# A change to a kernel

A Trainium2 kernel in raw Bass. Each change is traced through the code before it is run; then its result is given, and at the end why.

## The inputs

From the reference program:

~~~python
D_MODEL = 1024
BATCH = 1
SEQ = 256
DEPTH = 2
HEAD_DIM = 64
N_Q_HEADS = 8
N_KV_HEADS = 2
GQA_GROUP = N_Q_HEADS // N_KV_HEADS
ATTN_WIDTH = N_Q_HEADS * HEAD_DIM
KV_WIDTH = N_KV_HEADS * HEAD_DIM
WINDOW = 128
BLOCK = 128
CONV_WIDTH = D_MODEL - ATTN_WIDTH
CONV_KERNEL = 31
IN_PROJ_WIDTH = ATTN_WIDTH + 2 * KV_WIDTH + 2 * CONV_WIDTH
D_FF_DENSE = 2816
N_EXPERTS = 8
TOP_K = 2
D_FF_EXPERT = 3584
N_DENSE = (DEPTH + 1) // 2
N_MOE = DEPTH // 2
NORM_EPS = 1e-6
kernel_name = "hybrid_swa_sink_conformer_moe"
_drawn_inputs = setup_inputs
def setup_inputs(seed: int = 0) -> dict:
    key = jax.random.key(seed)
    ks = jax.random.split(key, 24)
    f32 = jnp.float32
    nrm = lambda k, shape, scale: jax.random.normal(k, shape, f32) * scale
    return {
        "x": nrm(ks[0], (BATCH, SEQ, D_MODEL), 1.0),
        "attn_norm_g": 1.0 + nrm(ks[1], (DEPTH, D_MODEL), 0.02),
        "w_in": nrm(ks[2], (DEPTH, D_MODEL, IN_PROJ_WIDTH), D_MODEL ** -0.5),
        "q_norm_g": 1.0 + nrm(ks[3], (DEPTH, HEAD_DIM), 0.02),
        "k_norm_g": 1.0 + nrm(ks[4], (DEPTH, HEAD_DIM), 0.02),
        "sinks": nrm(ks[5], (DEPTH, N_Q_HEADS), 0.5),
        "conv_w": nrm(ks[6], (DEPTH, CONV_KERNEL, CONV_WIDTH), CONV_KERNEL ** -0.5),
        "conv_b": nrm(ks[7], (DEPTH, CONV_WIDTH), 0.02),
        "conv_ln_g": 1.0 + nrm(ks[8], (DEPTH, CONV_WIDTH), 0.02),
        "conv_ln_b": nrm(ks[9], (DEPTH, CONV_WIDTH), 0.02),
        "w_out": nrm(ks[10], (DEPTH, D_MODEL, D_MODEL), D_MODEL ** -0.5),
        "ffn_norm_g": 1.0 + nrm(ks[11], (DEPTH, D_MODEL), 0.02),
        "dense_w_gate": nrm(ks[12], (N_DENSE, D_MODEL, D_FF_DENSE), D_MODEL ** -0.5),
        "dense_w_up": nrm(ks[13], (N_DENSE, D_MODEL, D_FF_DENSE), D_MODEL ** -0.5),
        "dense_w_down": nrm(ks[14], (N_DENSE, D_FF_DENSE, D_MODEL), D_FF_DENSE ** -0.5),
        "w_router": nrm(ks[15], (N_MOE, D_MODEL, N_EXPERTS), D_MODEL ** -0.5),
        "moe_w_gate": nrm(ks[16], (N_MOE, N_EXPERTS, D_MODEL, D_FF_EXPERT), D_MODEL ** -0.5),
        "moe_w_up": nrm(ks[17], (N_MOE, N_EXPERTS, D_MODEL, D_FF_EXPERT), D_MODEL ** -0.5),
        "moe_w_down": nrm(ks[18], (N_MOE, N_EXPERTS, D_FF_EXPERT, D_MODEL), D_FF_EXPERT ** -0.5),
    }
def setup_inputs(seed=0):
    import zlib
    import numpy as np
    out = dict(_drawn_inputs(seed))
    spreads = {}
    factors = {'q_norm_g': 3.058, 'k_norm_g': 5.324, 'sinks': 2.879}
    for name, (base, spread) in spreads.items():
        noise = np.random.default_rng([zlib.crc32(name.encode()), seed]).standard_normal(out[name].shape)
        drawn = base * np.exp(spread * noise) if base else spread * noise
        out[name] = __import__('jax').numpy.asarray(drawn.astype(out[name].dtype))
    for name, factor in factors.items():
        out[name] = (out[name] * factor).astype(out[name].dtype)
    return out
~~~

## The kernel

This version passes the check below. Parts that the changes do not touch are left out, as marked.

~~~python
from contextlib import ExitStack
import concourse.bass as bass
from concourse import mybir
F32 = mybir.dt.float32
F32R = mybir.dt.float32r
I32 = mybir.dt.int32
BF16 = mybir.dt.bfloat16
ALU = mybir.AluOpType
ACT = mybir.ActivationFunctionType
AX = mybir.AxisListType
P = 128
WINDOW = 128
# ... lines 13 to 15 left out
TERMS = ((0, 0), (0, 1), (1, 0))
def hybrid_trunk(nc, x, attn_norm_g, w_in, q_norm_g, k_norm_g, sinks, conv_w, conv_b, conv_ln_g,
                 conv_ln_b, w_out, ffn_norm_g, dense_w_gate, dense_w_up, dense_w_down,
                 w_router, moe_w_gate, moe_w_up, moe_w_down, out):
    _, S, D = x.shape
    L, _, IN_W = w_in.shape
    HD = q_norm_g.shape[1]
    NH = sinks.shape[1]
    TAPS, CW = conv_w.shape[1], conv_w.shape[2]
    AW = NH * HD
    KVW = (IN_W - AW - 2 * CW) // 2
    NKV = KVW // HD
    DFF = dense_w_gate.shape[2]
    NE, EFF = moe_w_gate.shape[1], moe_w_gate.shape[3]
    NB = S // P
    KC = D // P
# ... lines 32 to 47 left out
    assert NB == 2 and KC == 8 and CC == 4 and HD == 64 and NKV == 2 and NH == 8 and L == 2
# ... lines 49 to 59 left out
    with ExitStack() as ctx:
        def sb(name, shape, dt=F32):
            return ctx.enter_context(nc.sbuf_tensor(name, shape, dt))
        def sem(name):
            return ctx.enter_context(nc.semaphore(name))
# ... lines 65 to 68 left out
        hT_both = sb("hT_both", [P, 2 * KC * S], F32R)
        cat = [sb("cat_high", [P, KC, S], F32R), sb("cat_low", [P, KC, S], F32R)]
# ... lines 71 to 102 left out
        wr = sb("wr", [P, KC, QUAD])
        gcols = sb("gcols", [P, 2 * L * KC])
# ... lines 105 to 141 left out
        ps = ctx.enter_context(nc.psum_tensor("ps", [P, 8, 512], F32))
# ... lines 143 to 148 left out
        GAIN = (0, L * KC, KC, L * KC + KC)
# ... lines 150 to 157 left out
        ln_sq = h_flat[:, 0:CC * S].rearrange("p (c t) -> p c t", c=CC)
        ln_sd = h_flat[:, D:D + S]
        ln_r = h_flat[:, D + S:D + 2 * S]
        ln_total = [gnorm[:, 0, n * S:(n + 1) * S] for n in range(2)]
        ln_pairs = gnorm[:, 0, 2 * S:4 * S].rearrange("p (c t) -> p c t", c=2)
        k_sq = work_a[:, 0:NB * KVW].rearrange("p (b n) -> p b n", b=NB)
        kdup = work_a[:, 512:1024].rearrange("p (b g r d) -> p b g r d", b=NB, g=NKV, r=2)
        kT = work_a[:, 1024:1536].rearrange("p (g t) -> p g t", g=NKV)
        qT = work_a[:, 2048:3072].rearrange("p (j t) -> p j t", j=HP)
        hT_pair = hT_both[:, :].rearrange("p (k n t) -> p k n t", k=KC, n=2)
        hT = [hT_pair[:, :, n, :] for n in range(2)]
        act_part = [act_both[:, n * 1024:(n + 1) * 1024].rearrange("p (u f) -> p u f", u=2) for n in range(2)]
        hrep = [t[:, 0:4 * SPAN].bitcast(F32).rearrange("p (g s) -> p g s", g=4) for t in (act_both, hT_both)]
        tap_rows = work_b[:, 0:L * P].rearrange("n (l m) -> n l m", l=L)
        VEC = 3 * L * CC
        vec_rows = work_b[0:VEC + 2 * L, L * P:(L + 1) * P]
        gain_rows = work_b[0:2 * L * KC, 3 * P:4 * P]
        wconv = [t[:, b, :].rearrange("p (i g m) -> p i g m", i=TG, g=4) for t in (gnorm, h_td) for b in range(2)]
        pT = work_a[:, :].rearrange("p (m h q) -> p m h q", m=3, h=NH)
        sc1 = work_b[:, :].rearrange("p (h s) -> p h s", h=NH)
        scores = [sc0[:, :, :], sc1]
        onehot = work_b[:, 0:NB * NE * P].rearrange("p (b e c) -> p b e c", b=NB, e=NE)
        hT_plain = work_a[:, 0:KC * S].rearrange("p (k t) -> p k t", k=KC)
        lgT = work_a[:, 2048:2048 + S]
        xrows = sc0[:, :, :].rearrange("p h s -> p (h s)")[:, 0:D]
        fetched_rows = sc0[:, :, :].rearrange("p h s -> p (h s)")[:, 0:D + 8]
        row_rstd = sc0[:, :, :].rearrange("p h s -> p (h s)")[:, 0:S]
        diag = sc0[:, :, :].rearrange("p h s -> p (h s)")[:, S:2 * S].rearrange("p (b t) -> p b t", b=NB)
        y_sb = work_a[:, 0:D]
        silu_t = work_a[:, 2048:2560]
        prod_t = work_a[:, 2560:3072]
        xg = [t.rearrange("p k (r c) -> p k r c", r=2) for t in hT]
        y_part = [hT_both[:, n * D:(n + 1) * D] for n in range(2)]
        x_loaded = [sem("x_loaded0"), sem("x_loaded1")]
        half_projected = sem("half_projected")
        gain_ready = sem("gain_ready")
        second_half_low = sem("second_half_low")
        diag_done = sem("diag_done")
        rstd_spread = sem("rstd_spread")
        rstd_copied = sem("rstd_copied")
        val_scaled = sem("val_scaled")
# ... lines 199 to 204 stand in the diff
        part_landed = [sem(f"part_landed{n}") for n in range(2)]
        half_high_done = sem("half_high_done")
        half_low_done = sem("half_low_done")
        consts_loaded = sem("consts_loaded")
        taps_loaded = sem("taps_loaded")
        sinks_loaded = sem("sinks_loaded")
        gain_rows_loaded = sem("gain_rows_loaded")
        gain_loaded = sem("gain_loaded")
        landed = [sem(f"landed{i}") for i in range(RAW_RING)]
        slot_claimed = sem("slot_claimed")
        w_high_done = sem("w_high_done")
        w_low_done = sem("w_low_done")
        w_used = sem("w_used")
        pool_consts = sem("pool_consts")
        dve_consts = sem("dve_consts")
        prm_turned = sem("prm_turned")
        prm_ready = sem("prm_ready")
        sq_done = sem("sq_done")
        rms_done = sem("rms_done")
        rstd_done = sem("rstd_done")
        h_done = sem("h_done")
        h_turned = sem("h_turned")
        hT_high_done = sem("hT_high_done")
        hT_low_done = sem("hT_low_done")
        sig_done = sem("sig_done")
        glu_done = sem("glu_done")
        first_replicated = sem("first_replicated")
        second_replicated = [sem(f"second_replicated{n}") for n in range(3)]
        SECOND = ((0, 6), (6, 11), (11, 16))
        wconv_built = sem("wconv_built")
        conv_done = sem("conv_done")
        conv_copied = sem("conv_copied")
        qk_sq_done = sem("qk_sq_done")
        v_done = sem("v_done")
        qk_ss_done = sem("qk_ss_done")
        qk_rms_done = sem("qk_rms_done")
        qk_step = sem("qk_step")
        qk_turned = sem("qk_turned")
        qkT_done = sem("qkT_done")
        scored = sem("scored")
        biased = sem("biased")
# ... lines 246 to 351 left out
        def shifted_copy(half, j, g):
            start = 2 * half * PITCH + j
            return (hrep[half][QUAD * j:QUAD * (j + 1), g, :],
# ... lines 355 to 357 left out
        def _(sp):
# ... lines 359 to 364 left out
            def front(l):
                b = S_FRONT[l]
                def channels(half, m):
                    col = (VAL, GATE)[m] + half * CW // 2
                    load(b + CHANNEL_SLOT[half, m], w_in_v[l, :, :, col:col + CW // 2], 8)
# ... lines 370 to 393 left out
            def replicate_second(l):
# ... lines 395 to 397 left out
                for n, (first, end) in enumerate(SECOND):
                    sp.wait_ge(second_replicated[n], 16 * (end - first) * (l + 1))
# ... lines 400 to 402 left out
            def dense_down(s, row):
                load(s, dd_v[:, row:row + 2, :], 2)
            def gate_up(s, e, g, i, per, half=(0, 1)):
                for n in half:
# ... lines 407 to 412 left out
            def expert_steps(s, experts, following, i, per):
                groups = [(e, g) for e in experts for g in range(EG)]
                for n, (e, g) in enumerate(groups):
# ... lines 416 to 421 left out
            def constants():
                for r, v in enumerate((conv_b, conv_ln_g, conv_ln_b)):
                    sp.dma_start(vec_rows[L * CC * r:L * CC * (r + 1), :], v.rearrange("l (c p) -> (l c) p", p=P)).then_inc(consts_loaded, 16)
                for r in range(2):
                    for n, g in enumerate((q_norm_g, k_norm_g)):
                        sp.dma_start(vec_rows[VEC + n * L:VEC + (n + 1) * L, r * HD:(r + 1) * HD], g).then_inc(consts_loaded, 16)
# ... lines 428 to 435 left out
            for f in range(DG - 1):
                dense_gate_up(S_DENSE + 2 + 3 * f, 256 * (f + 1))
                dense_down(S_DENSE + 4 + 3 * f, 2 * f)
            dense_down(S_DENSE + 3 * DG - 1, 2 * (DG - 1))
# ... lines 440 to 448 left out
            for n, (hf, t) in enumerate(((0, 0), (0, 1), (1, 0), (1, 1))):
                sp.wait_ge(combined, 5 + n)
                sp.dma_start(out_v[:, t, hf * 512:(hf + 1) * 512], xr[:, t, hf * 512:(hf + 1) * 512]).then_inc(out_stored, 16)
            sp.wait_ge(out_stored, 16 * 2 * NB)
        @block.gpsimd
        def _(pool):
# ... lines 455 to 485 left out
            def conv(l):
                pool.wait_ge(sq_done, 8 * l + 2)
                pool.wait_ge(hT_low_done, 2 * KC * l + KC)
# ... lines 489 to 556 left out
            def pick(rows, t):
# ... lines 558 to 561 left out
                link(pool.tensor_copy(rows[:, :, :], row_f[:, :, :]))
# ... lines 563 to 567 left out
            pool.tensor_tensor(wr[:, :, 0:NE], wr[:, :, 0:NE], gcols[:, GAIN[3]:GAIN[3] + KC].unsqueeze(2).to_broadcast([P, KC, NE]), ALU.mult).then_inc(router_scaled, 1)
# ... lines 569 to 599 left out
            def fetch_rows(rows, done, fetched):
                for n, (b, r) in enumerate(ROWS):
                    if done + n:
                        pool.wait_ge(combined, done + n)
                    pool.indirect_dma_start(out=xrows[:, :], out_offset=None, in_=y_dram[:, :],
                                            in_offset=bass.IndirectOffsetOnAxis(ap=rows[:, r, b:b + 1], axis=0)).then_inc(fetched, 16)
# ... lines 606 to 616 left out
        def _(act):
            def high(s, i=None, per=0):
                act.wait_ge(landed[s % RAW_RING], at(i, per // RAW_RING * 16, 16 * (s // RAW_RING + 1)))
                if s >= PART_RING:
                    act.wait_ge(w_used, at(i, per, s - PART_RING + 1))
                act.activation(w_part[0][:, s % PART_RING, :], raw[:, s % RAW_RING, :], ACT.Copy).then_inc(w_high_done, 1)
            def turned_high(q, ks):
                for k in ks:
                    act.wait_ge(h_turned, KC // 2 * q + turned_bank(k) + 1)
                    if k % 4 > 1:
                        act.wait_ge(hT_low_done, KC * q + k - 1)
                    act.activation(hT[0][:, k, :], turned(k), ACT.Copy,
                                   scale=gcols[:, GAIN[q] + k:GAIN[q] + k + 1]).then_inc(hT_high_done, 1)
            def opening():
                def high_part(s, n):
                    part = slice(n * SLOT // 4, (n + 1) * SLOT // 4)
# ... lines 633 to 656 left out
            def norm(q, slots, split=True):
# ... lines 658 to 662 left out
                if split:
                    turned_high(q, range(KC // 2))
                if not split:
                    for j in range(2):
                        act.wait_ge(h_turned, KC // 2 * q + j + 1)
# ... lines 668 to 672 left out
                if not split:
                    act.wait_ge(routed, 1)
                    act.activation(lgT, ps[:, 4, 0:S], ACT.Copy).then_inc(lgT_ready, 1)
                    act.wait_ge(h_turned, KC // 2 * q + 3)
# ... lines 677 to 679 left out
                if split:
                    turned_high(q, range(KC // 2, KC))
# ... lines 682 to 685 left out
                for slot in slots:
                    high(slot)
# ... lines 688 to 697 left out
            def front(l):
# ... lines 699 to 707 left out
                def gate(half):
                    act.wait_ge(gate_scaled, 2 * l + half + 1)
                    act.activation(sig[half], sig[half], ACT.Sigmoid).then_inc(sig_done, 1)
# ... lines 711 to 715 left out
                act.wait_ge(w_used, b + Q_SLOT + 2)
# ... lines 717 to 720 left out
                act.wait_ge(w_used, b + KV_SLOT + 1)
# ... lines 722 to 727 left out
                act.activation(qkr[:, :], qkss[:, :], ACT.Sqrt, scale=1.0 / HD, bias=eps_t[:, :]).then_inc(qk_rms_done, 1)
# ... lines 729 to 783 left out
            def act_copy(n, k, i, per_n):
                act.wait_ge(act_turned, at(i, per_n, n + k + 1))
                act.activation(act_part[0][:, k % 2, :], ps[:, 2, :], ACT.Copy).then_inc(act_high_done, 1)
            def expert_steps(s, n, e, experts, following, i, pers):
                per_s, per_n, per_e = pers
                for k in range(experts * EG):
# ... lines 790 to 793 left out
                    first = i is None and k == 0
                    if not first and (not last or i is not None):
                        act_copy(n, k, i, per_n)
                    if not last:
                        high(t + 3, i, per_s)
                        if first:
                            act_copy(n, k, i, per_n)
                        act.wait_ge(w_used, at(i, per_s, t + 2))
# ... lines 802 to 813 left out
                    if i is None and last:
                        for hf in range(2):
                            act.wait_ge(y_half, hf + 1)
                            act.activation(y_part[0][:, hf * 512:(hf + 1) * 512], ps[:, 4 + hf, :], ACT.Copy).then_inc(y_high_done, 1)
                    elif k % EG == EG - 1:
                        x_ = e + k // EG
                        act.wait_ge(w_used, at(i, per_s, t + (2 if last else 6)))
                        act.wait_ge(y_free, at(i, per_e, x_ + 1))
                        act.activation(y_sb, ps[:, 4:6, :].rearrange("p a n -> p (a n)"), ACT.Copy).then_inc(y_copied, 1)
            for n, g in enumerate((attn_norm_g, ffn_norm_g)):
                act.dma_start(gain_rows[n * L * KC:(n + 1) * L * KC, :], g.rearrange("l (k p) -> (l k) p", p=P)).then_inc(gain_rows_loaded, 16)
# ... lines 825 to 837 left out
            act.activation(act_part[0][:, 0, :], prod_t, ACT.Copy).then_inc(act_high_done, 1)
            high(b + 4)
            for f in range(DG - 1):
# ... lines 841 to 847 left out
                act.activation(act_part[0][:, 1 - u, :], prod_t, ACT.Copy).then_inc(act_high_done, 1)
# ... lines 849 to 855 left out
            for n, k in enumerate(BY_BANK):
                act.wait_ge(first_gathered, n // 2 + 1)
                act.activation(xg[0][:, k, 0, :], first_rows(k), ACT.Copy, scale=gcols[:, GAIN[3] + k:GAIN[3] + k + 1]).then_inc(first_high_done, 1)
            act.wait_ge(first_high_done, KC)
# ... lines 860 to 864 left out
            act.wait_ge(w_used, S_MOE + 2)
# ... lines 866 to 869 left out
            def one_pass(e, m):
# ... lines 871 to 874 left out
                act.wait_ge(w_used, at(m, OVER, S_OVER + 2))
# ... lines 876 to 881 left out
        def _(dve):
# ... lines 883 to 891 left out
            def low_half(s, n):
                dve.wait_ge(w_high_done, s + 1)
                part = slice(n * SLOT // 2, (n + 1) * SLOT // 2)
                dve.tensor_tensor(w_part[1][:, s % PART_RING, part], raw[:, s % RAW_RING, part], w_part[0][:, s % PART_RING, part],
                                  ALU.subtract).then_inc((second_half_low, w_low_done)[n], 1)
            def turned_low(q, ks):
                for k in ks:
                    dve.wait_ge(hT_high_done, KC * q + k + 1)
                    dve.scalar_tensor_tensor(out=hT[1][:, k, :], in0=turned(k), scalar=gcols[:, GAIN[q] + k:GAIN[q] + k + 1],
                                             in1=hT[0][:, k, :], op0=ALU.mult, op1=ALU.subtract).then_inc(hT_low_done, 1)
# ... lines 902 to 913 left out
            HALVES = [(b, slice(h * D // 2, (h + 1) * D // 2)) for b in range(NB) for h in range(2)]
            def add_rows(q, n):
                b, cols = HALVES[n]
                if n < 3:
                    dve.wait_ge(half_projected, 3 * (q - 1) + n + 1)
                else:
                    dve.wait_ge(w_used, (S_DENSE, S_FRONT[1], S_MOE)[q - 1])
                y = ps[:, 4 + 2 * b:6 + 2 * b, :].rearrange("p a n -> p (a n)")[:, cols]
                if q == 2:
                    dve.scalar_tensor_tensor(out=xr[:, b, cols], in0=y, scalar=rstd[:, 1, b:b + 1], in1=xr[:, b, cols],
                                             op0=ALU.mult, op1=ALU.add).then_inc(x_added, 1)
                else:
                    dve.tensor_tensor(xr[:, b, cols], xr[:, b, cols], y, ALU.add).then_inc(x_added, 1)
            def opening():
                dve.wait_ge(gain_spread, 1)
                dve.tensor_copy(gcols[:, :], ps[:, 6, 0:2 * L * KC]).then_inc(gain_ready, 1)
                def low_part(s, n):
                    part = slice(n * SLOT // 4, (n + 1) * SLOT // 4)
# ... lines 932 to 945 left out
            def norm(q, s):
# ... lines 947 to 950 left out
                turned_low(q, range(2, KC))
# ... lines 952 to 955 left out
            def norm_for_routing():
# ... lines 957 to 960 left out
                dve.wait_ge(h_turned, KC // 2 * 3 + 4)
# ... lines 962 to 969 left out
            def scale_rows(n):
                for b, cols in HALVES[n:n + 1]:
                    dve.scalar_tensor_tensor(out=h_td[:, b, cols], in0=xr[:, b, cols], scalar=rstd[:, 3, b:b + 1],
                                             in1=gnorm[:, 1, cols], op0=ALU.mult, op1=ALU.mult).then_inc(h_done, 1)
# ... lines 974 to 993 left out
            def front(l):
# ... lines 995 to 1000 left out
                def scale_val(half):
                    dve.wait_ge(w_used, b + CHANNEL_SLOT[half, 0] + 1)
                    dve.wait_ge(rstd_copied, 2 * l + 1)
                    by_row_rstd(hpad[:, 2 * half:2 * half + 2, PAD:PAD + S], ps[:, 4 + half, :].rearrange("p (c t) -> p c t", c=2)).then_inc(val_scaled, 1)
                def scale_gate(half):
                    dve.wait_ge(w_used, b + CHANNEL_SLOT[half, 1] + 1)
                    by_row_rstd(sig[half], ps[:, 6 + half, :].rearrange("p (c t) -> p c t", c=2)).then_inc(gate_scaled, 1)
                def glu(half):
                    dve.wait_ge(val_scaled, 2 * l + half + 1)
                    dve.wait_ge(sig_done, 2 * l + half + 1)
                    dve.tensor_tensor(hpad[:, 2 * half:2 * half + 2, PAD:PAD + S], hpad[:, 2 * half:2 * half + 2, PAD:PAD + S],
                                      sig[half], ALU.mult).then_inc(glu_done, 1)
# ... lines 1013 to 1016 left out
                if l == 0:
# ... lines 1018 to 1020 left out
                    dve.tensor_scalar(qkg[:, 0, :], ps[:, 3, L * P + VEC:L * P + VEC + L], HD ** -0.5, None, ALU.mult).then_inc(prm_ready, 1)
# ... lines 1022 to 1028 left out
                dve.tensor_reduce(qkss_b[:, :, 0:NH], q_sq.rearrange("p b (h d) -> p b h d", d=HD), AX.X, ALU.add).then_inc(qk_ss_done, 1)
                low(b + 7)
                dve.wait_ge(qk_sq_done, 4 * l + 4)
                dve.tensor_reduce(qkss_b[:, :, NH:], k_sq.rearrange("p b (h d) -> p b h d", d=HD), AX.X, ALU.add).then_inc(qk_ss_done, 1)
# ... lines 1033 to 1035 left out
                kr = qkr_b[:, :, NH:].unsqueeze(3).to_broadcast([P, NB, NKV, HD])
                k_ps = ps[:, 2, :].rearrange("p (b m d) -> p b m d", b=NB, d=HD)[:, :, 0:NKV, :]
                for r in range(2):
                    dve.tensor_tensor(kdup[:, :, :, r, :], k_ps, kr, ALU.mult).then_inc(qk_ready, 1)
                dve.tensor_tensor(q_n.rearrange("p b (h d) -> p b h d", d=HD), ps[:, 0:2, :].rearrange("p b (h d) -> p b h d", d=HD),
                                  qkr_b[:, :, 0:NH].unsqueeze(3).to_broadcast([P, NB, NH, HD]), ALU.mult).then_inc(qk_ready, 1)
# ... lines 1042 to 1108 left out
            def first_low():
                for n, k in enumerate(BY_BANK):
# ... lines 1111 to 1113 left out
                dve.wait_ge(first_low_done, KC)
# ... lines 1115 to 1135 left out
            def y_low(hf):
                dve.wait_ge(y_high_done, hf + 1)
                dve.tensor_tensor(y_part[1][:, hf * 512:(hf + 1) * 512], ps[:, 4 + hf, :],
                                  y_part[0][:, hf * 512:(hf + 1) * 512], ALU.subtract).then_inc(y_low_done, 1)
            def add_scattered(hf, b):
                dve.wait_ge(scattered, 2 * hf + b + 1)
                dve.scalar_tensor_tensor(out=xr[:, b, hf * 512:(hf + 1) * 512], in0=ps[:, 2 * hf + b, :], scalar=last_w[:, b:b + 1],
                                         in1=xr[:, b, hf * 512:(hf + 1) * 512], op0=ALU.mult, op1=ALU.add).then_inc(combined, 1)
            def act_low(n, k, i, per_n):
                dve.wait_ge(act_high_done, at(i, per_n, DG + n + k + 1))
                dve.tensor_tensor(act_part[1][:, k % 2, :], ps[:, 2, :], act_part[0][:, k % 2, :], ALU.subtract).then_inc(act_low_done, 1)
            def expert_steps(s, n, e, experts, following, i, pers):
                per_s, per_n, per_e = pers
                for k in range(experts * EG):
# ... lines 1150 to 1153 left out
                    first = i is None and k == 0
                    if first:
# ... lines 1156 to 1169 left out
                    if not first:
# ... lines 1171 to 1175 left out
                    dve.wait_ge(w_used, at(i, per_s, t + 4))
# ... lines 1177 to 1204 left out
            dve.wait_ge(w_used, b + 1)
# ... lines 1206 to 1208 left out
            dve.wait_ge(w_used, b + 2)
# ... lines 1210 to 1212 left out
            dve.tensor_tensor(act_part[1][:, 0, :], prod_t, act_part[0][:, 0, :], ALU.subtract).then_inc(act_low_done, 1)
            low(b + 4)
            for f in range(DG - 1):
                u = f % 2
                t = b + 2 + 3 * f
                dve.wait_ge(w_used, t + 1)
                dve.wait_ge(act_low_done, f + 1)
                both_parts(silu_t, 0).then_inc(gate_taken, 1)
                dve.wait_ge(gate_taken, f + 1)
                by_row_rstd(silu_t.rearrange("p (f t) -> p f t", f=2), silu_t.rearrange("p (f t) -> p f t", f=2)).then_inc(dense_scaled, 1)
                low(t + 3)
                dve.wait_ge(w_used, t + 2)
                both_parts(prod_t, 2).then_inc(up_taken, 1)
                dve.wait_ge(up_taken, f + 1)
# ... lines 1227 to 1230 left out
                dve.tensor_tensor(act_part[1][:, 1 - u, :], prod_t, act_part[0][:, 1 - u, :], ALU.subtract).then_inc(act_low_done, 1)
# ... lines 1232 to 1234 left out
            low(S_MOE)
            norm_for_routing()
            route()
            low(S_MOE + 2)
            first_low()
            low(S_MOE + 3)
            low(S_MOE + 4)
            low(S_MOE + 5)
            dve.wait_ge(w_used, S_MOE + 4)
            dve.wait_ge(silu_done, DG + 1)
            dve.tensor_tensor(prod_t, ps[:, 1, :], silu_t, ALU.mult).then_inc(prod_done, 1)
            n_passes = expert_steps(S_MOE + 4, 0, 0, NE, False, None, (0, 0, 0))
            def one_pass(e, m):
                dve.tensor_scalar(pos[:, :, :], possel[:, :, :], -float(P), None, ALU.add).then_inc(shifted, 1)
                dve.wait_ge(shifted, m + 1)
                for b in range(NB):
                    dve.tensor_tensor(onehot[:, b], iota_c[:, :].unsqueeze(1).to_broadcast([P, NE, P]),
                                      pos[:, b, :].unsqueeze(2).to_broadcast([P, NE, P]), ALU.is_equal).then_inc(onehot_done, 1)
                for j in range(3):
                    low(S_OVER + j, m, OVER)
                gather_low(m, 1, NE)
                low(S_OVER + 3, m, OVER)
                low(S_OVER + 4, m, OVER)
                dve.wait_ge(w_used, at(m, OVER, S_OVER + 4))
                dve.wait_ge(silu_done, at(m, EG, DG + NE * EG + 1))
                dve.tensor_tensor(prod_t, ps[:, 1, :], silu_t, ALU.mult).then_inc(prod_done, 1)
                low(S_OVER + 5, m, OVER)
                expert_steps(S_OVER + 4, NE * EG, NE, 1, False, m, (OVER, EG, 1))
            def late_rows():
                for n in range(2 * NB):
                    combine(n, late_fetched)
            overflow_passes(dve, n_passes, one_pass, late_rows)
        @block.tensor
        def _(pe):
            def mm(out_, lhsT, rhs, start, stop=False):
                return pe.matmul(out_, lhsT, rhs, start=start, stop=stop, skip_group_check=True)
            def terms(out_, tokens, tidx, weights, widx, start, stop, weights_move=True):
                for n, (a, w) in enumerate(TERMS):
                    x_ = tokens[a][tidx]
                    w_ = weights[w][widx]
                    lhsT, rhs = (x_, w_) if weights_move else (w_, x_)
                    last = mm(out_, lhsT, rhs, start and n == 0, stop and n == 2)
                return last
            def slot(s, k, i=None, per=0):
                pe.wait_ge(w_low_done, at(i, per, s + 1))
                return [part_slot(0, s, k), part_slot(1, s, k)]
            def order(j):
                if j == 3:
                    return [(t, k, hf) for t in range(NB) for hf in range(2) for k in range(2)]
                return [(t, k, hf) for k in range(2) for t in range(NB) for hf in range(2)]
            def turn(b, ks):
                for j in ks:
                    for bank in range(2):
                        for k in (4 * j + bank, 4 * j + bank + 2):
                            last = pe.transpose(turned(k)[:, b * P:(b + 1) * P], xr[:, b, k * P:(k + 1) * P], ident[:, :])
                        if b == NB - 1:
                            last.then_inc(h_turned, 1)
            def turn_early(q):
                for n in range(3):
                    pe.wait_ge(x_added, 4 * (q - 1) + n + 1)
                    turn(n // 2, (n % 2,))
            def turn_rest(q):
                pe.wait_ge(x_added, 4 * (q - 1) + 4)
                turn(1, (1,))
            def spread_rstd(q):
                pe.wait_ge(diag_done, NB * (q + 1))
                for b in range(NB):
                    last = mm(ps[:, 7 if q == 1 else 2, b * P:(b + 1) * P], ones[:, :], diag[:, b, :], True, True)
                last.then_inc(rstd_spread, 1)
            def first_slots(q, s, outs):
                for m in range(2):
                    w = [part_slot(n, s + m, 8) for n in range(2)]
                    for ks in (range(KC // 2), range(KC // 2, KC)):
                        if ks.start and (q or m):
                            pe.wait_ge(w_low_done, s + m + 1)
                        elif m == 1 and q:
                            pe.wait_ge(second_half_low, q + 1)
                        elif q:
                            pe.wait_ge(w_low_done, s + 1)
                        for k in ks:
                            if q and m == 0 and k == 2:
                                turn_rest(q)
                            if m == 0:
                                pe.wait_ge(hT_low_done, KC * q + k + 1)
                            if q == 0 and m == 0 and k in (0, 2, 4):
                                pe.wait_ge(half_low_done, k // 2 + 1)
# ... lines 1321 to 1326 left out
                            for c in range(2):
                                last = terms(outs[m][:, c * S:(c + 1) * S], hT, (slice(None), k, slice(None)), w, (slice(None), k, slice(c * P, (c + 1) * P)),
                                             k == 0 and c == 0, k == KC - 1, weights_move=False)
                        if q and m == 1 and not ks.start:
                            spread_rstd(q)
                    last.then_inc(w_used, 1)
            def front(l):
                b = S_FRONT[l]
                def columns(half, m, c, ks):
                    w = slot(b + CHANNEL_SLOT[half, m], 8)
                    o = ps[:, 4 + 2 * m + half, c * S:(c + 1) * S]
                    for k in ks:
                        last = terms(o, hT, (slice(None), k, slice(None)), w, (slice(None), k, slice(c * P, (c + 1) * P)),
                                     k == 0 and c == 0, k == KC - 1, weights_move=False)
                    return last
                first_slots(2 * l, b, [ps[:, 4 + 2 * m, :] for m in range(2)])
                columns(1, 0, 0, range(KC))
                if l == 0:
                    spread_rstd(0)
                columns(1, 0, 1, range(KC)).then_inc(w_used, 1)
# ... lines 1347 to 1352 left out
                for j in range(2):
                    w = slot(b + Q_SLOT + j, 4)
                    for k in range(4):
                        for t in range(NB):
                            last = terms(ps[:, t, :], hT, (slice(None), 4 * j + k, slice(t * P, (t + 1) * P)), w, (slice(None), k, slice(None)),
                                         j == 0 and k == 0, j == 1 and k == 3)
                    last.then_inc(w_used, 1)
                w = slot(b + KV_SLOT, 8)
                for k in range(8):
                    for t in range(NB):
                        last = terms(ps[:, 2, t * 2 * KVW:(t + 1) * 2 * KVW], hT, (slice(None), k, slice(t * P, (t + 1) * P)), w, (slice(None), k, slice(None)),
                                     k == 0 and t == 0, k == 7)
                last.then_inc(w_used, 1)
                columns(1, 1, 0, range(KC))
                columns(1, 1, 1, range(KC // 2))
# ... lines 1368 to 1379 left out
                columns(1, 1, 1, range(KC // 2, KC)).then_inc(w_used, 1)
                pe.wait_ge(qkT_done, 2 * l + 2)
                pe.wait_ge(v_done, NB * (l + 1))
                for t in range(NB):
# ... lines 1384 to 1387 left out
                    for h in range(NH):
                        r, m = h % 2, head_place(h)
                        o = ps[:, T1_BANK[m // per_bank] if t else 2 + m // per_bank, (m % per_bank) * n:(m % per_bank + 1) * n]
                        last = mm(o, qT[r * HD:(r + 1) * HD, h // 2, t * P:(t + 1) * P], kT[r * HD:(r + 1) * HD, h // (NH // NKV), 0:n], True, True)
                    last.then_inc(scored, 1)
                def conv_chunk(c):
                    if c == 0:
                        pe.wait_ge(first_replicated, 16 * 16 * (l + 1))
                    if c == 2:
                        for n, (first, end) in enumerate(SECOND):
                            pe.wait_ge(second_replicated[n], 16 * (end - first) * (l + 1))
                    pe.wait_ge(wconv_built, CC * l + c + 1)
                    for i in range(TG):
                        for g in range(4):
                            last = mm(ps[QUAD * g:QUAD * (g + 1), CONV_BANK + c // 2, c % 2 * S:(c % 2 + 1) * S], wconv[c][:, i, g, :],
# ... lines 1403 to 1410 left out
                def attend(t):
                    pe.wait_ge(pT_done, 3 * l + (1, 3)[t])
                    for g in range(NKV):
                        for r in range(2):
                            h0 = g * (NH // NKV) + r
                            o = ps[r * HD:(r + 1) * HD, 0, 2 * g * P:(2 * g + 2) * P]
                            for kb in range(t + 1):
                                last = mm(o, v_sb[:, kb, g * HD:(g + 1) * HD], pT[:, t + kb, h0:h0 + 3:2, :], kb == 0, kb == t)
                    last.then_inc(pv_done, 1)
                conv_chunk(0)
                conv_chunk(1)
                conv_chunk(2)
                turn_probs(0)
                conv_chunk(3)
                attend(0)
                turn_probs(1)
                turn_probs(2)
                pe.wait_ge(ln_added, 2 * l + 1)
                mm(ps[:, 1, 0:S], mean_w[:, :], ln_total[0], True, True).then_inc(ln_sum, 1)
                def project(j, blocks=range(NB)):
                    w = slot(b + OUT_SLOT + j, 2)
                    for t, k, hf in order(j):
                        if t not in blocks:
                            continue
                        if j == 3 and (t, k, hf) == (1, 0, 1):
                            turn_early(2 * l + 1)
                        last = terms(ps[:, 4 + 2 * t + hf, :], cat, (slice(None), 2 * j + k, slice(t * P, (t + 1) * P)), w, (slice(None), k, slice(hf * 512, (hf + 1) * 512)),
                                     j == 0 and k == 0, j == 3 and k == 1)
                        if j == 3 and k == 1 and (t, hf) != (1, 1):
                            last.then_inc(half_projected, 1)
                    if NB - 1 in blocks:
                        last.then_inc(w_used, 1)
                pe.wait_ge(conv_copied, CC * (l + 1))
                pe.wait_ge(cat_low_done, 4 * l + 1)
                project(0, (0,))
                attend(1)
                pe.wait_ge(ln_added, 2 * l + 2)
                mm(ps[:, 1, S:2 * S], mean_w[:, :], ln_total[1], True, True).then_inc(ln_sum, 1)
                project(1, (0,))
                pe.wait_ge(cat_low_done, 4 * l + 2)
                project(0, (1,))
                project(1, (1,))
                pe.wait_ge(cat_low_done, 4 * l + 3)
# ... lines 1454 to 1471 stand in the diff
                for t, f, hf in order(3 if stop else 0):
                    if stop and (t, f, hf) == (1, 0, 1):
                        turn_early(2)
                    last = terms(ps[:, 4 + 2 * t + hf, :], a, (slice(None), f, slice(t * P, (t + 1) * P)), w, (slice(None), f, slice(hf * 512, (hf + 1) * 512)),
                                 start and f == 0, stop and f == 1)
                    if stop and f == 1 and (t, hf) != (1, 1):
                        last.then_inc(half_projected, 1)
                last.then_inc(w_used, 1)
            def gather_first(b, ns):
                pe.wait_ge(onehot_done, b + 1)
                for n in ns:
                    for k in (4 * (n // 2) + n % 2, 4 * (n // 2) + n % 2 + 2):
                        last = mm(first_rows(k), xr[:, b, k * P:(k + 1) * P], onehot[:, b, 0, :], k % 4 < 2 and b == 0, b == 1)
                    if b == NB - 1:
                        last.then_inc(first_gathered, 1)
            def gather(i, per, e, e_reg):
                for j in range(2):
                    for k in range(4):
                        for b in range(NB):
                            last = mm(ps[:, (3, 6)[j], k * P:(k + 1) * P], h_td[:, b, (4 * j + k) * P:(4 * j + k + 1) * P],
                                      onehot[:, b, e_reg, :], k == 0 and b == 0, b == 1)
                    last.then_inc(gathered, 1)
            def turn_rows(i, per, e):
                pe.wait_ge(rows_scaled, at(i, per, e))
                for j in range(2):
                    for k in range(4):
                        last = pe.transpose(ps[:, (3, 6)[j], k * P:(k + 1) * P], xrows[:, (4 * j + k) * P:(4 * j + k + 1) * P], ident[:, :])
                    last.then_inc(gathered, 1)
            def arriving_rows(j, w):
                for a, ns in ((0, range(2)), (1, range(1))):
                    for m in range(4):
                        k = BY_BANK[4 * j + m] - 4 * j
                        pe.wait_ge((first_high_done, first_low_done)[a], 4 * j + m + 1)
                        for n in ns:
                            last = mm(ps[:, 0, :], xg[a][:, 4 * j + k, 0, :], w[n][:, k, :], (a, j, m, n) == (0, 0, 0, 0), (a, j, m) == (1, 1, 3))
                return last
            def gate_up(s, r, i, per, arriving=False, ms=range(2)):
                for m in ms:
                    for j in range(2):
                        w = slot(s + 2 * m + j, 4, i, per)
                        if arriving and m == 0:
                            last = arriving_rows(j, w)
                            last.then_inc(w_used, 1)
                            continue
                        for k in range(4):
                            last = terms(ps[:, m, :], xg, (slice(None), 4 * j + k, r, slice(None)), w, (slice(None), k, slice(None)),
                                         j == 0 and k == 0, j == 1 and k == 3)
                        last.then_inc(w_used, 1)
# ... lines 1520 to 1523 left out
            def down_and_scatter(t, a):
                def scatter(hf, b, part):
                    return mm(ps[:, 2 * hf + b, :], slot_of[:, b, :], y_part[part][:, hf * 512:(hf + 1) * 512], part == 0, part == 1)
                pe.wait_ge(slot_copied, 1)
                for j in range(2):
                    w = slot(t + j, 2)
                    for hf in range(2):
                        for f in range(2):
                            last = terms(ps[:, 4 + hf, :], a, (slice(None), 2 * j + f, slice(None)), w, (slice(None), f, slice(hf * 512, (hf + 1) * 512)),
# ... lines 1533 to 1548 left out
                pe.sem_inc(w_used, 2)
                pe.sem_inc(y_copied, 1)
                return n_passes
            def expert_steps(s, n, e, experts, following, i, pers):
                per_s, per_n, per_e = pers
                for k in range(experts * EG):
# ... lines 1555 to 1573 left out
                    a = [p_[:, k % 2, :].rearrange("p (f c) -> p f c", f=4) for p_ in act_part]
                    if last_step and i is None:
                        return down_and_scatter(t, a)
                    mid = i is None and k == experts * EG - 2
                    for j in range(2):
                        w = slot(t + (0 if last_step else 4) + j, 2, i, per_s)
                        if j == 1 and mid:
                            pe.wait_ge(prod_done, at(i, per_n, DG + n + k + 2))
                            turn_act()
                        for f in range(2):
                            for hf in range(2):
                                last = terms(ps[:, 4 + hf, :], a, (slice(None), 2 * j + f, slice(None)), w, (slice(None), f, slice(hf * 512, (hf + 1) * 512)),
                                             k % EG == 0 and j == 0 and f == 0, k % EG == EG - 1 and j == 1 and f == 1)
                        last.then_inc(w_used, 1)
                    if not last_step and not mid:
                        pe.wait_ge(prod_done, at(i, per_n, DG + n + k + 2))
                        turn_act()
            def idle(n):
                for _ in range(n):
                    mm(ps[:, 7, 0:2 * P], ones[:, :], ones[:, :].unsqueeze(1).to_broadcast([P, 2, P]), True, True)
            pe.wait_ge(dve_consts, 3)
            idle(4)
            pe.wait_ge(ident_ready, 2)
            pe.wait_ge(dve_consts, DVE_CONSTS)
            def turn_half(j, banks):
                pe.wait_ge(x_loaded[j], 16)
                for bank in banks:
                    for b in range(NB):
                        for k in (4 * j + bank, 4 * j + bank + 2):
                            last = pe.transpose(turned(k)[:, b * P:(b + 1) * P], xr[:, b, k * P:(k + 1) * P], ident[:, :])
                    last.then_inc(h_turned, 1)
            turn_half(0, (0,))
            pe.wait_ge(gain_rows_loaded, 32)
            pe.transpose(ps[:, 6, 0:2 * L * KC], gain_rows, ident[0:2 * L * KC, 0:2 * L * KC]).then_inc(gain_spread, 1)
            turn_half(0, (1,))
            turn_half(1, range(2))
            front(0)
            b = S_DENSE
            first_slots(1, b, [ps[:, 4 + m, :] for m in range(2)])
            for f in range(DG - 1):
                dense_gate_up(b + 2 + 3 * f, f)
                pe.wait_ge(act_low_done, f + 1)
                if f == 0:
# ... lines 1617 to 1623 stand in the diff
            def fill(n, bank):
                for _ in range(n):
                    mm(ps[:, bank, :], zero_r[:, :], w_part[0][:, S_MOE % PART_RING, 0:512], True, True)
            def router(i, rows):
                for g in range(4):
                    last = mm(ps[QUAD * g:QUAD * (g + 1), 4, 0:rows], wr[:, 4 * i + g, :], hT_plain[:, 4 * i + g, 0:rows], i == 0, i == 1)
                return last
            pe.wait_ge(router_scaled, 1)
            pe.wait_ge(w_low_done, S_MOE + 1)
            pe.wait_ge(hT_plain_done, 2)
            router(0, S)
            pe.wait_ge(hT_plain_done, 4)
            router(1, P).then_inc(routed, 1)
            turn_rest(3)
            pe.wait_ge(lgT_ready, 1)
            mm(ps[:, 0, 0:NE], lgT[:, 0:P], mask[:, 0:NE], True, True).then_inc(summed, 1)
            mm(ps[:, 5, 0:NE], lgT[:, P:S], mask[:, 0:NE], True)
            pe.wait_ge(hT_plain_done, 6)
            for k in range(4, KC):
                last = mm(ps[:, 5, 0:NE], hT_plain[:, k, P:S], wr[:, k, 0:NE], False, k == KC - 1)
            last.then_inc(summed, 1)
            fill(3, 7)
            pe.wait_ge(pool_consts, 12)
            pe.wait_ge(rank_tiles, 1)
            pe.wait_ge(sel_done, 1)
            mm(ps[:, 4, 0:NE], tri[:, :], sel[:, 0, :], True, True).then_inc(counted, 1)
            fill(3, 7)
            gather_first(0, range(2))
            pe.wait_ge(sel_done, 2)
            mm(ps[:, 7, 0:NE], tri[:, :], sel[:, 1, :], True)
            mm(ps[:, 7, 0:NE], ones_b[:, :], sel[:, 0, :], False, True)
            mm(ps[:, 7, NE:2 * NE], ones_b[:, :], sel[:, 0, :], False)
            mm(ps[:, 7, NE:2 * NE], ones_b[:, :], sel[:, 1, :], False, True).then_inc(counted, 1)
            gather_first(0, range(2, 4))
            gather_first(1, range(4))
            pe.sem_inc(gathered, 2)
            gate_up(S_MOE, 0, None, 0, arriving=True)
            pe.wait_ge(silu_done, DG + 1)
            gate_up(S_MOE + 4, 0, None, 0, ms=(0,))
            pe.wait_ge(prod_done, DG + 1)
            turn_act()
# ... lines 1665 to 1694 left out
~~~

## The check

Each version is built for the chip and then run in the instruction-level simulator with its race detector on. The run must end, and the outputs must be finite and agree with the reference within bounds. A version can fail by a data race, a semaphore race, a deadlock, NaN or inf, wrong values, a read of memory that it has not written, or a refusal by the build. The simulator fills memory that was never written with NaN and refuses most reads of bytes that still belong to an earlier tile.

## Change 1, to the kernel above

~~~diff
--- before.py
+++ after.py
@@ -199,6 +199,7 @@
         gate_scaled = sem("gate_scaled")
         dense_scaled = sem("dense_scaled")
         gate_taken = sem("gate_taken")
+        rows_swapped = sem("rows_swapped")
         up_taken = sem("up_taken")
         ident_ready = sem("ident_ready")
         gain_spread = sem("gain_spread")
@@ -1454,18 +1455,40 @@
                 project(2)
                 pe.wait_ge(cat_low_done, 4 * l + 4)
                 project(3)
+            def row_tiles(first, w, wcols, tokens, out, start, stop):
+                for (o, h) in ((0, 0), (1, 1)) if first else ((0, 1), (1, 0)):
+                    rows = slice(h * HD, (h + 1) * HD)
+                    last = mm(out[o], w[rows, :][:, wcols[o]], tokens[rows], start and first, stop and not first)
+                return last
             def dense_gate_up(s, n):
-                for m in range(2):
-                    w = slot(s + m, 8)
-                    if n:
-                        pe.wait_ge((gate_taken, up_taken)[m], n)
-                    for f in range(2):
-                        cols = slice(f * P, (f + 1) * P)
+                for first in (True, False):
+                    for m in range(2):
+                        w = slot(s + m, 8)
+                        if first and n:
+                            pe.wait_ge((gate_taken, up_taken)[m], n)
+                        if not first:
+                            pe.wait_ge(rows_swapped, 4 * n + m + 1)
+                        cols = [slice(f * P, (f + 1) * P) for f in range(2)]
                         for k in range(KC):
-                            mm(ps[:, 2 * m + f, :], w[0][:, k, cols], hT_pair[:, k, :, :], k == 0)
+                            row_tiles(first, w[0][:, k, :], cols, hT_pair[:, k, :, :], [ps[:, 2 * m + f, :] for f in range(2)], k == 0, False)
                         for k in range(KC):
-                            last = mm(ps[:, 2 * m + f, 0:S], w[1][:, k, cols], hT[0][:, k, :], False, k == KC - 1)
-                    last.then_inc(w_used, 1)
+                            last = row_tiles(first, w[1][:, k, :], cols, hT[0][:, k, :], [ps[:, 2 * m + f, 0:S] for f in range(2)], False, k == KC - 1)
+                        last.then_inc(rows_swapped if first else w_used, 1)
+            def dense_down_tiles(s, u, n):
+                w = slot(s, 2)
+                a = [t[:, u, :].rearrange("p (f t) -> p f t", f=2) for t in act_part]
+                for first in (True, False):
+                    for t in range(NB):
+                        if not first:
+                            pe.wait_ge(rows_swapped, 4 * n + 3 + t)
+                        for f in range(2):
+                            for ap, wp in TERMS:
+                                for (hf, h) in ((0, 0), (1, 1)) if first else ((0, 1), (1, 0)):
+                                    rows = slice(h * HD, (h + 1) * HD)
+                                    last = mm(ps[:, 4 + 2 * t + hf, :], a[ap][rows, f, t * P:(t + 1) * P], w[wp][rows, f, hf * 512:(hf + 1) * 512], False)
+                        if first:
+                            last.then_inc(rows_swapped, 1)
+                last.then_inc(w_used, 1)
             def dense_down(s, u, start, stop):
                 w = slot(s, 2)
                 a = [t[:, u, :].rearrange("p (f t) -> p f t", f=2) for t in act_part]
@@ -1617,7 +1640,7 @@
                     pe.wait_ge(rstd_copied, 2)
                     for bank in range(4, 8):
                         mm(ps[:, bank, 0:P], zero_r[:, :], zero_r[:, :], True)
-                dense_down(b + 4 + 3 * f, f % 2, False, False)
+                dense_down_tiles(b + 4 + 3 * f, f % 2, f)
             pe.wait_ge(act_low_done, DG)
             dense_down(S_FRONT[1] - 1, 0, False, True)
             front(1)
~~~

### Trace

1. The hunks, in order.
 - A semaphore `rows_swapped` is added.
 - `row_tiles` is new: two matmuls with 64 contraction rows each, into `out[0]` and `out[1]`.
 - `dense_gate_up` now runs a pass `first=True` over m=0,1, then a pass `first=False`, on banks 0-3. `w_used` moves to the second pass.
 - `dense_down_tiles` is new and does the same on banks 4-7.
 - In the dense loop `dense_down(...)` becomes `dense_down_tiles(b + 4 + 3 * f, f % 2, f)`. The last down step keeps `dense_down`.

2. Coverage of the gate/up product. In the first pass the pairs are (0,0),(1,1): output f=0 takes rows 0-63 and f=1 takes rows 64-127. In the second pass they are (0,1),(1,0). Every output receives both halves once per k. The terms are `w[0]` against `hT_pair` (high and low tokens, 512 columns) and `w[1]` against `hT[0]` (columns 0:S), as the removed lines had. `wcols[o]` gives column block o for bank 2m+o, matching the removed `2 * m + f`. The sum is complete.

3. Accumulation flags in gate/up. `start and first` is true at k=0 only in the first pass, once for bank 2m and once for bank 2m+1. M is 128, so each start covers all four quadrants of its own bank. The second pass has `start` False throughout and adds onto set bits. The stop flag falls on k=7 of `w[1]` in the second pass. Does the second start, in bank 2m+1, clear bank 2m? The Trainium skill's PSUM page makes the zero region one 2 KiB bank, so it does not.

4. Row tiles and banks in the gate/up pass. The PSUM page says that two TensorE writes from different row tiles into one bank × quadrant collide unless software orders them. In the first pass, banks 0 and 2 are written only by rows 0-63, and banks 1 and 3 only by rows 64-127. The second pass swaps this, so bank 0 changes tile. The line between is `pe.wait_ge(rows_swapped, 4 * n + m + 1)`. The increment for m sits on the last matmul of that m, which is `out[1]`, rows 64-127. Does it also cover the preceding matmul into `out[0]` on the other tile? The TensorE page states that matmuls complete in program order, also across row tiles, and that one increment on the last is sound. Covered.

5. Counting `rows_swapped`. Per n: gate gives 4n+1, up 4n+2, down t=0 4n+3, down t=1 4n+4.
 - n=0: waits 1, 2, then 3, 4.
 - n=1: waits 5, 6, 7, 8.
 - n=DG-2: waits 4(DG-2)+1 up to 4(DG-2)+4.

 Each wait stands after its own increment in PE program order, so none waits on something later. All increments come from PE in order, so no value can be reached by a different one.

6. `dense_down_tiles`. First pass: bank 4+2t+hf uses rows hf; second pass uses the other half. For each of f=0,1 and the three TERMS both halves are added. For t=0 the second pass waits 4n+3, for t=1 4n+4, each the end of that t's first pass. Between trips, bank 4 goes from rows 64-127 (second pass, n) to rows 0-63 (first pass, n+1). Is that ordered? Between them lies `dense_gate_up` n+1, whose second pass waits `rows_swapped` 4(n+1)+1; that increment completes after the earlier down matmuls. Ordered. For gate/up banks the same question on trip n+1 is closed by `gate_taken`/`up_taken`, which DVE raises after reading behind `w_used`.

7. The zeroing at f=0 is full-array: `mm(ps[:, bank, 0:P], zero_r, zero_r, True)` for banks 4-7, followed directly by half-row matmuls with start False. The start clears bits over the whole bank; columns 0:P add to zero, columns 128-511 are overwritten by the first half and then accumulated. Could the zeroing overlap a half-row matmul into bank 4? The full-array matmul occupies both row groups, so the tile is not disjoint from it, and matmuls start and complete in order. The page's hazard concerns different row tiles of one tiling mode. The same holds where the closing `dense_down` follows the last tiled step.

8. Readers of banks 0-3. DVE reads banks 0,1 after `w_used` t+1, now incremented at the end of m=0's second pass; both row halves are in by then. PE meanwhile writes banks 2,3. The up read waits t+2. At n=0 there is no taken-wait, and up's banks are written a little earlier than before; their former contents are transposes at most, and `first_slots(1, ...)` already waited `hT_low_done` for every k, behind which both ACT and DVE reads lie. (The definition of `turned` is left out.)

9. Could the earlier need for slot s+1 block? Up's first pass waits `w_low_done` for slot t+1 before `w_used` for slot t. In DVE the dense loop's printed head waits `w_used, t + 1` first, so the lows of t+1 must already be in the queue: the loop is printed unbroken from its start to `low(t + 3)`, and slots t+1 and t+2 come before it (`low(b + 4)` before the loop is slot t+2 for f=0). ACT's `high(t+1)` needs `w_used` ≥ t+2-PART_RING. PE has then given t, so any ring of two or more suffices. PART_RING's value is left out, but the passing code's `first_slots` and `part_slot` treat it as a ring, and a depth of one would have serialized `low(t + 3)` before `w_used, t + 2`, slot t+1 still being in use: a depth of one would have hung there. No cycle.

10. Reuse of buffers. The weight slot is released only by the final matmul of the second pass, so both passes read intact parts. `w_used` still rises in slot order: gate, up, down. `act_part[..][:, 1 - u]` is rewritten by trip f+1 only behind `w_used` that includes down f, whose increment is on the last t=1 matmul. Held.

11. Operand legality. `w[rows, :][:, wcols[o]]` is [64, 128]; `tokens[rows]` is [64, 2, 256] or [64, 256]; both start at partition 0 or 64 together, as `qT[r * HD:...]` and `kT` do in scoring. Outputs are 512 fp32 at most, one bank, 128 partitions. Whether the builder minds the float32r dtype with 64 rows the Trainium skill does not say; it states no such limit, and the start partitions are ones it allows. One more semaphore stays a small addition.

12. The riskiest access is bank 0 changing from row tile 0 to row tile 1; `pe.wait_ge(rows_swapped, 4 * n + m + 1)` closes it, with its counterpart `4 * n + 3 + t` for banks 4-7. Sums, starts, counts and releases agree. The forecast is a pass, with residual doubt on how full-array and half-row writes to one bank are judged.

Verdict before the run: it passes the check (chance of passing: 80 in 100).

### Result

The version passed the check. It also gave the right result on a Trainium2 chip.

## Why change 1 passed

A near version failed with a data race:

~~~text
PsumBankConflict: PSUM bank conflict (core 0): PE WRITE(ps) and the earlier PE WRITE(ps) both use PSUM bank 0, partitions 0-31, and nothing orders them: the earlier instruction is PE instruction #719 and engine PE is only synchronized with PE instructions through #632. PSUM collision: two Tensor Engine matmuls from different row tiles (stationary operands at SBUF partitions 0 and 64, tiling mode 64x128) write the same PSUM bank quadrant (partitions 0-127 and 0-127) without ordering. The PE array runs different row tiles of one tiling mode concurrently; on trn2 this is NRT error 1004 (PSUM_COLLISION) at 4 or more fp32 columns per matmul and silently wrong sums at 1-2 columns.
[cut]
~~~

From that version to this one:

~~~diff
--- before.py
+++ after.py
@@ -200,4 +200,5 @@
         dense_scaled = sem("dense_scaled")
         gate_taken = sem("gate_taken")
+        rows_swapped = sem("rows_swapped")
         up_taken = sem("up_taken")
         ident_ready = sem("ident_ready")
@@ -1276,11 +1277,4 @@
                     last = mm(out_, lhsT, rhs, start and n == 0, stop and n == 2)
                 return last
-            def row_halves(outs, tokens, tidxs, weights, widxs, start, stop):
-                half = [slice(h * HD, (h + 1) * HD) for h in range(2)]
-                for n, (a, w) in enumerate(TERMS):
-                    for o, h in ((0, 0), (1, 1), (0, 1), (1, 0)):
-                        last = mm(outs[o], tokens[a][tidxs[o]][half[h]], weights[w][widxs[o]][half[h]],
-                                  start and n == 0 and o == h, stop and n == 2 and o != h)
-                return last
             def slot(s, k, i=None, per=0):
                 pe.wait_ge(w_low_done, at(i, per, s + 1))
@@ -1462,17 +1456,38 @@
                 pe.wait_ge(cat_low_done, 4 * l + 4)
                 project(3)
+            def row_tiles(first, w, wcols, tokens, out, start, stop):
+                for (o, h) in ((0, 0), (1, 1)) if first else ((0, 1), (1, 0)):
+                    rows = slice(h * HD, (h + 1) * HD)
+                    last = mm(out[o], w[rows, :][:, wcols[o]], tokens[rows], start and first, stop and not first)
+                return last
             def dense_gate_up(s, n):
-                for m in range(2):
-                    w = slot(s + m, 8)
-                    if n:
-                        pe.wait_ge((gate_taken, up_taken)[m], n)
-                    for n in range(2):
+                for first in (True, False):
+                    for m in range(2):
+                        w = slot(s + m, 8)
+                        if first and n:
+                            pe.wait_ge((gate_taken, up_taken)[m], n)
+                        if not first:
+                            pe.wait_ge(rows_swapped, 4 * n + m + 1)
+                        cols = [slice(f * P, (f + 1) * P) for f in range(2)]
                         for k in range(KC):
-                            for f, h in ((0, 0), (1, 1), (0, 1), (1, 0)):
-                                rows = slice(h * HD, (h + 1) * HD)
-                                o = ps[:, 2 * m + f, 0:S] if n else ps[:, 2 * m + f, :]
-                                last = mm(o, w[n][rows, k, f * P:(f + 1) * P], hT[0][rows, k, :] if n else hT_pair[rows, k, :, :],
-                                          n == 0 and k == 0 and f == h, n == 1 and k == KC - 1 and f != h)
-                    last.then_inc(w_used, 1)
+                            row_tiles(first, w[0][:, k, :], cols, hT_pair[:, k, :, :], [ps[:, 2 * m + f, :] for f in range(2)], k == 0, False)
+                        for k in range(KC):
+                            last = row_tiles(first, w[1][:, k, :], cols, hT[0][:, k, :], [ps[:, 2 * m + f, 0:S] for f in range(2)], False, k == KC - 1)
+                        last.then_inc(rows_swapped if first else w_used, 1)
+            def dense_down_tiles(s, u, n):
+                w = slot(s, 2)
+                a = [t[:, u, :].rearrange("p (f t) -> p f t", f=2) for t in act_part]
+                for first in (True, False):
+                    for t in range(NB):
+                        if not first:
+                            pe.wait_ge(rows_swapped, 4 * n + 3 + t)
+                        for f in range(2):
+                            for ap, wp in TERMS:
+                                for (hf, h) in ((0, 0), (1, 1)) if first else ((0, 1), (1, 0)):
+                                    rows = slice(h * HD, (h + 1) * HD)
+                                    last = mm(ps[:, 4 + 2 * t + hf, :], a[ap][rows, f, t * P:(t + 1) * P], w[wp][rows, f, hf * 512:(hf + 1) * 512], False)
+                        if first:
+                            last.then_inc(rows_swapped, 1)
+                last.then_inc(w_used, 1)
             def dense_down(s, u, start, stop):
                 w = slot(s, 2)
@@ -1626,5 +1641,5 @@
                     for bank in range(4, 8):
                         mm(ps[:, bank, 0:P], zero_r[:, :], zero_r[:, :], True)
-                dense_down(b + 4 + 3 * f, f % 2, False, False)
+                dense_down_tiles(b + 4 + 3 * f, f % 2, f)
             pe.wait_ge(act_low_done, DG)
             dense_down(S_FRONT[1] - 1, 0, False, True)
~~~

The riskiest place is each output bank changing row tile. In `row_tiles` the first pass pairs `((0, 0), (1, 1))`, so bank 2m takes rows 0-63 and bank 2m+1 rows 64-127; the second pass swaps them. The swap is ordered by `pe.wait_ge(rows_swapped, 4 * n + m + 1)`, whose increment sits on the last first-pass matmul of that m. The TensorE page says matmuls complete in program order, so it covers both tiles. In `dense_down_tiles`, `4 * n + 3 + t` does the same for banks 4-7. The banks' return to the first pairing on the next trip is behind later waits: `gate_taken`/`up_taken` for 0-3, the gate/up `rows_swapped` wait for 4-7.

The near version ran `(0, 0), (1, 1), (0, 1), (1, 0)` inside each k with no wait between. Its message shows that: two PE writes to bank 0, stationary operands at partitions 0 and 64, tiling mode 64x128, PE synchronized only through #632 while the earlier write is #719. The lines are the near version's `dense_gate_up` loop: its bank 0 is m=0, f=0, and no other line that differs and is called writes row halves. The message prints no source line.

The deciding rule is in the message and the PSUM page: different row tiles of one tiling mode may not write one bank × quadrant unordered.

The trace in hindsight. Steps 4 to 6 decided it: the tile swap, the counts 4n+1 to 4n+4, and the order between trips. In step 9 the place of the lows of t+1 is an inference, since their calls are in left-out lines, but it holds: `w_low_done` counts slots in order, and the loop is printed unbroken from its head to `low(t + 3)`. Step 9 is false in "a depth of one would have hung there": with a ring of one, `high(t + 3)` would wait for `w_used` t+3, which PE reaches through the down step of slot t+2, on an `act_low_done` f+1 already given, so no printed line makes a hang there. PART_RING is unprinted; the pass itself shows that it is at least two, since up's first pass now needs slot t+1 before slot t is released. Step 8 leans on the left-out `turned`. The pass settles, in the checker, step 12's doubt on full-array beside half-row writes, and step 11's on 64-row float32r; the chip's right result agrees for this run.

To carry over. When a matmul is split into row tiles of one tiling mode that swap PSUM banks, check that a PE semaphore wait that covers the last write of one tile, or an explicit drain, stands between that write and the first write of the other into the same bank × quadrant, on every trip.
